# A change to a kernel

A Trainium2 kernel in raw Bass. Each change is traced through the code before it is run; then its result is given, and at the end why.

## The inputs

From the reference program:

~~~python
D_MODEL = 1024
BATCH = 1
SEQ = 1024
DEPTH = 2
CHUNK = 64
N_EVEN = (DEPTH + 1) // 2
N_ODD = DEPTH // 2
RMS_EPS = 1e-6
L2_EPS = 1e-6
F32 = jnp.float32
BRANCH_WIDTH = D_MODEL // 2
MIX_WIDTH = 2 * BRANCH_WIDTH
GDN_HEAD_DIM = 128
GDN_HEADS = BRANCH_WIDTH // GDN_HEAD_DIM
GDN_CONV = 4
SWA_HEAD_DIM = 64
SWA_Q_HEADS = BRANCH_WIDTH // SWA_HEAD_DIM
SWA_KV_HEADS = SWA_Q_HEADS // 4
SWA_KV_WIDTH = SWA_KV_HEADS * SWA_HEAD_DIM
SWA_WINDOW = 128
SWA_WINDOW_CHUNKS = SWA_WINDOW // CHUNK
REL_BUCKETS = 32
REL_MAX_DIST = SWA_WINDOW
S5_GROUP = 16
S5_GROUPS = BRANCH_WIDTH // S5_GROUP
S5_STATE = 64
RWKV_HEAD_DIM = 64
RWKV_HEADS = BRANCH_WIDTH // RWKV_HEAD_DIM
RWKV_DECAY_LORA = 64
RWKV_A_LORA = 64
RWKV_GN_EPS = 64e-5
RWKV_SHIFT_WIDTH = 3 * BRANCH_WIDTH + RWKV_DECAY_LORA + RWKV_A_LORA
EVEN_SIZES = (3 * BRANCH_WIDTH, GDN_HEADS, GDN_HEADS, BRANCH_WIDTH, BRANCH_WIDTH, SWA_KV_WIDTH, SWA_KV_WIDTH, BRANCH_WIDTH)
EVEN_COLS = sum(EVEN_SIZES)
~~~

The reference program's inputs, by name, type and shape:

~~~text
x: float32 [1, 1024, 1024]
even_norm: float32 [1, 1024]
even_w_in: float32 [1, 1024, 3336]
gdn_conv_w: float32 [1, 4, 1536]
gdn_a_log: float32 [1, 4]
gdn_dt_bias: float32 [1, 4]
gdn_out_norm: float32 [1, 128]
swa_q_norm: float32 [1, 64]
swa_k_norm: float32 [1, 64]
swa_sinks: float32 [1, 8]
even_w_out: float32 [1, 1024, 1024]
rel_bias: float32 [32, 8]
odd_norm: float32 [1, 1024]
odd_w_in: float32 [1, 1024, 3200]
s5_lambda_re: float32 [1, 32, 64]
s5_lambda_im: float32 [1, 32, 64]
s5_log_step: float32 [1, 32]
s5_b_re: float32 [1, 32, 64, 16]
s5_b_im: float32 [1, 32, 64, 16]
s5_c_re: float32 [1, 32, 16, 64]
s5_c_im: float32 [1, 32, 16, 64]
s5_d: float32 [1, 512]
s5_w_glu: float32 [1, 512, 1024]
rwkv_mu: float32 [1, 1664]
rwkv_w0: float32 [1, 512]
rwkv_w2: float32 [1, 64, 512]
rwkv_a0: float32 [1, 512]
rwkv_a2: float32 [1, 64, 512]
rwkv_k_k: float32 [1, 512]
rwkv_k_a: float32 [1, 512]
rwkv_r_k: float32 [1, 8, 64]
rwkv_ln_w: float32 [1, 512]
rwkv_ln_b: float32 [1, 512]
odd_w_out: float32 [1, 1024, 1024]
~~~

## The kernel

This version passes the check below. Parts that the changes do not touch are left out, as marked.

~~~python
from contextlib import ExitStack
import math
import numpy as np
import concourse.bass as bass
from concourse import mybir
F32 = mybir.dt.float32
F32R = mybir.dt.float32r
I32 = mybir.dt.int32
ALU = mybir.AluOpType
ACT = mybir.ActivationFunctionType
AX = mybir.AxisListType.X
D, T, P = 1024, 1024, 128
KT = D // P
NT = T // P
W = D // 2
WB = W // P
# ... lines 17 to 30 left out
C_PARAM = C_SUM2 + 63
# ... lines 32 to 54 left out
    for at, n, scale, eps in ((0, 8, 1, 64 * RMS_EPS), (8, 2, 1 / 64, RMS_EPS), (10, 4, 128, 128 * L2_EPS), (14, 4, 1, L2_EPS)):
# ... lines 56 to 62 left out
class Core:
    def __init__(self, nc, ctx):
        self.nc, self.ctx = nc, ctx
        self.taken = []
        self.output_stored = [nc.alloc_semaphore(name=f"output_stored{i}") for i in range(3)]
        ctx.enter_context(nc.allow_non_contiguous_dma(reason="per-channel vectors"))
        self.base = -(-nc.sbuf_base // 64) * 64
        self.areas = [(lo, hi, nc.alloc_sbuf_tensor_at(name, [P, hi - lo], F32, offset=self.base + 4 * lo))
                      for name, lo, hi in AREAS]
        self.ps = ctx.enter_context(nc.psum_tensor("banks", [P, 8, 512], F32))
    def sem(self, name, kept=False):
        handle = self.nc.alloc_semaphore(name=name)
        if not kept:
            self.taken.append(handle)
        return handle
    def old_sems(self):
        old, self.taken = self.taken, []
        return old
    def clear(self, pool, old):
        for handle in old:
            pool.sem_clear(handle)
    def release(self, old):
        for handle in old:
            self.nc.release_semaphore(handle)
# ... lines 87 to 92 left out
    def at(self, col, shape, rows=(0, P)):
        n = int(np.prod(shape))
        (lo, area), = [(lo, area) for lo, hi, area in self.areas if lo <= col and col + n <= hi]
        v = area[rows[0]:rows[1], col - lo:col - lo + n]
        if len(shape) == 1:
            return v
        names = "abcd"[:len(shape)]
        return v.rearrange(f"p ({' '.join(names)}) -> p {' '.join(names)}", **{x: s for x, s in zip(names[1:], shape[1:])})
A_CST = 0
# ... lines 102 to 104 left out
A_BIG = 4224
A_F = [20608 + 4096 * i for i in range(7)]
A_T = 49280
# ... lines 108 to 112 left out
        self.eng, self.sem, self.n = eng, sem, 0
# ... lines 114 to 120 left out
def three_passes(nc, out, w, x, start, stop):
    nc.tensor.matmul(out, w[0], x[1], start=start, stop=False)
    nc.tensor.matmul(out, w[1], x[0], start=False, stop=False)
    return nc.tensor.matmul(out, w[0], x[0], start=False, stop=stop)
def norm_transpose(co, tag, src, gain, ahead, first=False):
# ... lines 126 to 132 left out
    ident = co.at(A_CST + C_ID, (P,))
    loaded = [co.sem(f"{tag}_loaded{i}") for i in range(4)]
# ... lines 135 to 140 left out
        def _(sp):
            for i in range(NT):
                if i >= 4:
                    sp.wait_ge(turned, 2 * (i - 3))
                sp.dma_start(ring[i % 4], src[i * P:(i + 1) * P, :]).then_inc(loaded[i % 4], 16)
                if i == 0:
                    sp.dma_start(gn, gain.rearrange("(k p) -> p k", p=P)).then_inc(gained, 16)
            for to, what, sem in ahead:
                sp.dma_start(to, what).then_inc(sem, 16)
# ... lines 150 to 203 left out
        def _(pool):
            for n in range(0, 2 * NT, 2):
                pool.wait_ge(high, n + 1)
                nc.gpsimd.tensor_tensor(part(xl, n), tmp[n % 4], part(xh, n).bitcast(F32), ALU.subtract).then_inc(low_even, 1)
# ... lines 208 to 223 left out
def project_ahead(co, tag, w, blocks, small=None):
    co.weights_in = [co.sem(f"{tag}_w{i}") for i in range(3)]
    co.small_in = co.sem(f"{tag}_small_in")
    loads = [(weight_slot(co, n), w[:, blocks[n][0]:blocks[n][0] + P].rearrange("(k p) n -> p k n", p=P), co.weights_in[n]) for n in range(3)]
# ... lines 228 to 237 left out
def side_by_side(co, *programs):
# ... lines 239 to 241 left out
        def _(sp):
            in_turn(sp, *of("sync"))
        @block.tensor
        def _(pe):
            in_turn(pe, *of("tensor"))
        @block.gpsimd
        def _(pool):
            in_turn(pool, *of("gpsimd"))
        @block.scalar
        def _(act):
            in_turn(act, *of("scalar"))
        @block.vector
        def _(dve):
            in_turn(dve, *of("vector"))
# ... lines 256 to 264 left out
def project(co, tag, w, blocks, conv_w=None, small=None, mu=None, also=None, beside=None, glu=None):
    nc = co.nc
    xh, xl = co.xt
    NW = 3
    wr = [weight_slot(co, i) for i in range(NW)]
    wh, wl = co.w_parts
# ... lines 271 to 277 left out
    loaded, small_in = co.weights_in, co.small_in
    narrow = co.at(A_F[4] + 3072, (T,), (0, 8))
    spilled, gate_in = ([co.sem(f"{tag}_{x}{i}") for i in range(2)] for x in ("spilled", "gate_in"))
    cw_in, cw_half, high, low, small_high, small_low, multiplied, evacuated, convolved, tanhed, finished, small_done, small_taken, small_turned, small_out, pads, dch = (
# ... lines 282 to 285 left out
    for n, (_, kind, _) in enumerate(blocks):
# ... lines 287 to 298 left out
    co.u_spilled = spilled
    with nc.Block() as block:
# ... lines 301 to 322 left out
        def _(pe):
# ... lines 324 to 331 left out
            for n in range(NB):
# ... lines 333 to 342 left out
                if n in glu_no:
                    if glu_no[n] == 0:
                        pe.wait_ge(glu["low"], WB)
                    for k in range(WB):
                        for part in range(2):
                            for h in range(2):
                                hs, kw = slice(h * 512, (h + 1) * 512), WB * part + k
                                last = three_passes(nc, co.ps[:, 4 * part + 2 * (n % 2) + h, :], (wh[n % 2][:, kw, :], wl[n % 2][:, kw, :]),
                                                    (glu["x"][0][k][:, hs], glu["x"][1][k][:, hs]), k == 0, k == WB - 1)
                else:
                    for h in range(2):
                        hs = slice(h * 512, (h + 1) * 512)
# ... lines 355 to 360 left out
        def _(pool):
            aside = Beside(beside, "gpsimd", pool)
            for r in raw:
                nc.gpsimd.memset(r[:, 0:4], 0.0).then_inc(pads, 1)
            if small is not None:
                pool.wait_ge(small_high, 1)
                nc.gpsimd.tensor_tensor(sl.rearrange("p k n -> p (k n)"), wsmall, sh.rearrange("p k n -> p (k n)").bitcast(F32), ALU.subtract).then_inc(small_low, 1)
            for n in range(NB):
                pool.wait_ge(high, n + 1)
                nc.gpsimd.tensor_tensor(wl[n % 2], wr[n % NW], wh[n % 2].bitcast(F32), ALU.subtract).then_inc(low, 1)
                aside.upto(n)
        @block.scalar
        def _(act):
# ... lines 374 to 400 left out
            for n, (col, kind, dst) in enumerate(blocks):
# ... lines 402 to 407 left out
                else:
                    free_slot(n)
                    act.wait_ge(multiplied, n + 1)
                    if kind in ("turned", "turned_gate"):
                        to, mine = by_chunk(out), mine.rearrange("p h (c j) -> p (h c) j", j=SC8)
                    else:
                        to = out.rearrange("p (h t) -> p h t", h=2)
# ... lines 415 to 484 left out
def norm_blocks(co, tag, items, params, fetch=(), ahead=(), beside=None):
    nc = co.nc
    R, Q = 32, T // 4
    sq = [co.at(A_T + 1024 * i, (T,)) for i in range(3)]
    rows = co.at(A_T + 2048, (Q,))
    high, low = co.row_parts
    scale, eps = (co.at(A_CST + C_PARAM + 2 * params + i, (1,)) for i in range(2))
# ... lines 492 to 496 left out
    paired, squared, summed, rooted, inverted, high_r, low_r, spread, normed, gated, fetched = (co.sem(f"{tag}_{x}") for x in (
        "paired", "squared", "summed", "rooted", "inverted", "high_r", "low_r", "spread", "normed", "gated", "fetched"))
    hs = [slice(512 * h, 512 * h + 512) for h in range(2)]
# ... lines 500 to 503 left out
            def _(sp):
                for dst, src, sem in ahead:
                    sp.dma_start(dst, src).then_inc(sem, 16)
                for dst, src in fetch:
                    sp.dma_start(dst, src).then_inc(fetched, 16)
                if fetch:
                    sp.wait_ge(fetched, 16 * len(fetch))
        @block.scalar
        def _(act):
            for n, item in enumerate(items):
                if n >= 3:
                    act.wait_ge(summed, n - 2)
                nc.scalar.activation(sq[n % 3], item[0], ACT.Square).then_inc(squared, 1)
            act.wait_ge(summed, N)
            nc.scalar.activation(rows, co.ps[:, 0, 0:Q], ACT.Sqrt, bias=eps, scale=scale).then_inc(rooted, 1)
            act.wait_ge(inverted, 1)
            for q, (_, of) in enumerate(quarters):
                nc.scalar.activation(high[:, of], rows, ACT.Copy, scale=own_quarter[:, q:q + 1]).then_inc(high_r, 1)
            if beside:
                beside["scalar"](act)
        @block.gpsimd
        def _(pool):
            for n in gates:
                pool.wait_ge(squared, n + 1)
                nc.gpsimd.tensor_tensor(items[n][0], items[n][0], items[n][3], ALU.mult).then_inc(gated, 1)
            if beside:
                beside["gpsimd"](pool)
# ... lines 531 to 572 left out
def invert(co, tag, store, at, narrow=False, pace=lambda t: t):
# ... lines 574 to 588 left out
    def gpsimd(pool):
        yield pace(0)
        nc.gpsimd.memset(v, 0.0).then_inc(cleared, 1)
        pool.wait_ge(cleared, 1)
        nc.gpsimd.memset(strided(v, 0, (B + 1, B)), 1.0).then_inc(cleared, 1)
        yield pace(34)
        pool.wait_ge(x_ready, 1)
        nc.gpsimd.memset(x11[0:32, :, 32:64], 0.0).then_inc(zeroed, 1)
# ... lines 597 to 725 left out
    return dict(gpsimd=gpsimd, vector=vector, scalar=scalar, tensor=tensor)
def gdn_gates(co, a_log, dt_bias):
# ... lines 728 to 736 left out
    loaded, on_act, on_dve, on_pe, dch = (co.sem(f"gate_{x}") for x in ("loaded", "on_act", "on_dve", "on_pe", "dch"))
    with nc.Block() as block:
        @block.sync
        def _(sp):
            sp.dma_start(dtb, dt_bias.rearrange("(o h) -> o h", o=1).to_broadcast([P, HG])).then_inc(loaded, 16)
            sp.dma_start(alog, a_log.rearrange("(o h) -> o h", o=1).to_broadcast([P, HG])).then_inc(loaded, 16)
# ... lines 743 to 776 left out
        def _(pe):
            pe.wait_ge(on_dve, 3)
            nc.tensor.matmul(co.ps[:, 0, 0:N], co.at(A_CST + C_UT0, (P,)), g, start=True, stop=True).then_inc(on_pe, 1)
            nc.tensor.matmul(co.ps[:, 1, 0:N], co.at(A_CST + C_ONE, (P,)), g, start=True, stop=True).then_inc(on_pe, 1)
def gdn_chunks(co):
# ... lines 782 to 786 left out
    ident = co.at(A_CST + C_ID, (P,))
# ... lines 788 to 793 left out
    cumulated, products, clipped, decayed, grown, masked, qkd, n_made, q_scaled, turned, k_out, v_out, sliced, dch = (
# ... lines 795 to 874 left out
        def _(pool):
            for c in range(NT):
                ct = slice(c * P, (c + 1) * P)
                pool.wait_ge(decayed, c + 1)
                if c:
                    pool.wait_ge(n_made, c)
                nc.gpsimd.tensor_tensor(di, dt2(co), incl, ALU.mult).then_inc(masked, 1)
                nc.gpsimd.tensor_tensor(ds, dt2(co), strict, ALU.mult).then_inc(masked, 1)
                pool.wait_ge(grown, c + 1)
                pool.wait_ge(products, c + 1)
                nc.gpsimd.tensor_tensor(q[:, :, ct], q[:, :, ct], eg, ALU.mult).then_inc(q_scaled, 1)
# ... lines 886 to 900 left out
        def _(pool):
            nc.gpsimd.memset(S, 0.0).then_inc(zeroed, 1)
# ... lines 903 to 955 left out
        def _(act):
            for c in range(NT):
                for pair in range(2):
                    n = 2 * c + pair
                    act.wait_ge(vn_made, n + 1)
                    if c:
                        act.wait_ge(outs, n - 1)
                    nc.scalar.activation(VN[:, 2 * pair:2 * pair + 2, :], bank(1, pair), ACT.Copy).then_inc(vn_out, 1)
                for pair in range(2):
                    act.wait_ge(outs, 2 * c + pair + 1)
                    nc.scalar.activation(o[:, 2 * pair:2 * pair + 2, c * P:(c + 1) * P], bank(2, pair), ACT.Copy).then_inc(o_out, 1)
def bias_beside(co, rel_bias, early):
# ... lines 968 to 971 left out
    co.skew = nc.dram_tensor("bias_by_query", (heads, 64 * 192), F32, kind="Internal").ap()
    tabled, hotted, tabulated, skewed = (co.sem(f"bias_{x}") for x in ("tabled", "hotted", "tabulated", "skewed"))
    def sync(sp):
        yield 3
        sp.dma_start(rb, rel_bias).then_inc(tabled, 16)
        loads = early(sp)
# ... lines 978 to 989 left out
    def tensor(pe):
        yield 3
        pe.wait_ge(tabled, 16)
        nc.tensor.matmul(co.ps[0:heads, 7, 0:192], rb, co.at(A_CST + C_HOT, (192,), (0, 32)), start=True, stop=True).then_inc(hotted, 1)
    def vector(dve):
        yield 4
        dve.wait_ge(hotted, 1)
        nc.vector.tensor_copy(table, co.ps[0:heads, 7, 0:192]).then_inc(tabulated, 1)
    return dict(sync=sync, tensor=tensor, vector=vector)
def swa_prepare(co, sinks):
    nc = co.nc
    kd, vw, bias, bias0 = swa_views(co)
# ... lines 1002 to 1005 left out
    with nc.Block() as block:
        @block.sync
        def _(sp):
            for h in range(2):
                sp.dma_start(kd[64 * h:64 * h + 64, 1 - h, 64:], kb[64 - 64 * h:128 - 64 * h, :]).then_inc(moved, 16)
            for h in range(2):
                slid = co.skew.rearrange("(b h) z -> h b z", h=2)[h][:, 63:63 + 64 * 191].rearrange("b (q x) -> q b x", x=191)
                sp.dma_start(bias[64 * h:64 * h + 64, :, :], slid[:, :, 0:P]).then_inc(biased, 16)
            sp.wait_ge(moved, 16 * 4)
        @block.gpsimd
        def _(pool):
            nc.gpsimd.memset(vbp[:, 0:64], 0.0).then_inc(padded, 1)
            nc.gpsimd.memset(kd[:, :, 0:64], 0.0).then_inc(padded, 1)
        @block.tensor
        def _(pe):
            pe.wait_ge(padded, 1)
            for n in range(NC):
                last = nc.tensor.transpose(co.ps[:, 2 + n // 4, (n % 4) * P:(n % 4 + 1) * P], vbp[:, 64 * n:64 * n + P], co.at(A_CST + C_ID, (P,)))
            last.then_inc(turned, 1)
        @block.scalar
        def _(act):
            for h in range(2):
                act.dma_start(sink[64 * h:64 * h + 64, :], sinks.rearrange("(o b h) -> h o b", o=1, h=2)[h].to_broadcast([64, WB])).then_inc(moved, 16)
            act.wait_ge(turned, 1)
            nc.scalar.activation(vw.rearrange("p (b n) d -> p b (n d)", b=4), co.ps[:, 2:6, :], ACT.Copy).then_inc(vout, 1)
        @block.vector
        def _(dve):
            for h in range(2):
                nc.vector.tensor_copy(kd[64 * h:64 * h + 64, h, 64:], kb[64 * h:64 * h + 64, :]).then_inc(out1, 1)
            nc.vector.memset(bias0[:, :, 0:64], NEG).then_inc(out1, 1)
            dve.wait_ge(biased, 32)
            nc.vector.tensor_copy(bias0[:, :, 64:P], bias[:, :, 64:P]).then_inc(out1, 1)
def swa_views(co):
    kd = co.at(A_BIG + 8192, (2, T + 64))
    vw = co.at(A_BIG + 8192 + 2176, (16, P))
    bias = co.at(A_BIG + 8192 + 2176 + 2048, (WB, P))
    bias0 = co.at(A_BIG + 8192 + 2176 + 2048 + 512, (WB, P))
    return kd, vw, bias, bias0
def swa_attend(co, zb):
    nc = co.nc
    kd, vw, bias, bias0 = swa_views(co)
    qb = co.at(A_F[3], (WB, T))
    sink = co.at(A_MISC + 564, (WB,))
    ident = co.at(A_CST + C_ID, (P,))
# ... lines 1050 to 1054 left out
    scored, maxed, inverted, shifted, powered, normed, turned, pt_out, mixed, gated, dch = (
        co.sem(f"swa_{x}") for x in ("scored", "maxed", "inverted", "shifted", "powered", "normed", "turned", "pt_out", "mixed", "gated", "dch"))
# ... lines 1057 to 1059 left out
    with nc.Block() as block:
        @block.tensor
        def _(pe):
# ... lines 1063 to 1075 left out
            for n in range(steps):
# ... lines 1077 to 1085 left out
                if n >= 2:
                    pe.wait_ge(gated, n - 1)
# ... lines 1088 to 1095 left out
                last.then_inc(mixed, 1)
        @block.vector
        def _(dve):
            link = Chain(dve, dch)
            def gate(n):
                dve.wait_ge(mixed, n + 1)
                z = zb[:, :, C * 64 * n:C * 64 * (n + 1)].rearrange("p b (c t) -> p b c t", c=C)
                nc.vector.tensor_tensor(z, z, co.ps[:, 6 + n % 2, :].rearrange("p (c b t) -> p b c t", b=WB, c=C), ALU.mult).then_inc(gated, 1)
            def first(n):
# ... lines 1105 to 1116 left out
                nc.vector.tensor_tensor(of_chunks(es[i]), sink_c, of_chunks(mx[i]), ALU.subtract).then_inc(maxed, 1)
# ... lines 1118 to 1130 left out
        def _(pool):
            def shift(n):
                pool.wait_ge(maxed, n + 1)
                nc.gpsimd.tensor_tensor(sc[n % 3], sc[n % 3], bc(mx[n % 3], P), ALU.subtract).then_inc(shifted, 1)
            shift(0)
            for n in range(steps):
                if n + 1 < steps:
                    shift(n + 1)
                pool.wait_ge(inverted, n + 1)
                nc.gpsimd.tensor_tensor(sc[n % 3], sc[n % 3], bc(sm[n % 3], P), ALU.mult).then_inc(normed, 1)
        @block.scalar
        def _(act):
            def power(n):
                act.wait_ge(shifted, n + 1)
                nc.scalar.activation(es[n % 3], es[n % 3], ACT.Exp).then_inc(powered, 1)
                nc.scalar.activation(sc[n % 3], sc[n % 3], ACT.Exp).then_inc(powered, 1)
            power(0)
            for n in range(steps):
                if n + 1 < steps:
                    power(n + 1)
                if n >= 2:
                    act.wait_ge(mixed, n - 1)
# ... lines 1153 to 1226 stand in the diff
    co.xt = [co.rounded(f"xt_{n}", A_BIG + 8192 * i, (KT, T)) for i, n in enumerate(("hi", "lo"))]
    co.w_parts = [[co.rounded(f"w_{n}{i}", A_F[5] + 3072 + 2048 * m + 1024 * i, (KT, P)) for i in range(2)] for m, n in enumerate(("hi", "lo"))]
    co.small_parts = [co.rounded(f"wsmall_{n}", A_MISC + 704 + 64 * i, (KT, 8)) for i, n in enumerate(("hi", "lo"))]
    co.row_parts = [co.rounded(f"rows_{n}", A_T + 1024 * i, (T,)) for i, n in enumerate(("hi", "lo"))]
    co.hot_r = co.rounded("one_hot", A_MISC + 832, (32,))
    co.pairs_r = co.rounded("pairs", A_T + 3072, (5, P))
    co.eps_at = {RMS_EPS: A_MISC + 568, GN_EPS: A_MISC + 569, 128 * L2_EPS: A_MISC + 570, 64 * RMS_EPS: A_MISC + 571}
    with nc.Block() as block:
        @block.sync
        def _(sp):
            sp.dma_start(co.at(A_CST, (C_ALL,)), cst).then_inc(co.constants_in, 16)
        @block.gpsimd
        def _(pool):
            for eps, col in co.eps_at.items():
                nc.gpsimd.memset(co.at(col, (1,)), eps).then_inc(set_, 1)
def even_layer(co, a, x, dst):
    nc = co.nc
    q, k, v, qb = ([co.at(A_F[i] + T * b, (T,)) for b in range(WB)] for i in range(4))
    za, zb = ([co.at(A_F[i] + T * b, (T,)) for b in range(WB)] for i in (5, 6))
# ... lines 1246 to 1249 left out
    zg = nc.dram_tensor("even_gates", (2 * WB, P, T), F32, kind="Internal").ap()
# ... lines 1251 to 1253 left out
    blocks += [(EVEN["zb"] + P * b, "gate", zg[WB + b]) for b in range(WB)]
    small = (EVEN["beta"], 2 * HG, co.at(A_MISC + 192, (NT, 2 * HG)))
    qn, kn, on = (co.at(A_MISC + 560 + i, (1,)) for i in range(3))
# ... lines 1257 to 1261 left out
    norm_transpose(co, "en", x, a["even_norm"][0], project_ahead(co, "ep", a["even_w_in"][0], blocks, small) + gains, first=True)
    project(co, "ep", a["even_w_in"][0], blocks, conv_w=a["gdn_conv_w"][0], small=small, also=(gains_in, 16 * len(gains)), beside=bias_beside(co, a["rel_bias"], s5_early(co, a)))
    norm_blocks(co, "eq", [(x_, 64, qn, None) for x_ in qb] + [(kb, 64, kn, None)] + [(x_, 128, 1.0, None) for x_ in q + k], 0,
                fetch=[(zb[b], zg[WB + b]) for b in range(WB)] + [(za[b], zg[b]) for b in range(WB)])
    swa_prepare(co, a["swa_sinks"][0])
    swa_attend(co, co.at(A_F[6], (WB, T)))
    gdn_gates(co, a["gdn_a_log"][0], a["gdn_dt_bias"][0])
    gdn_chunks(co)
    side_by_side(co, invert(co, "gi", store_slot(co, 0), GDN_INVERT))
    gdn_state(co)
# ... lines 1272 to 1279 stand in the diff
TP1 = 6.28125
TP2 = float(np.float32(np.floor((TWO_PI - TP1) * 2 ** 21) / 2 ** 21))
TP3 = TWO_PI - TP1 - TP2
MAGIC = 12582912.0
def complex_product(nc, link, out, x, y, t):
    tt = nc.vector.tensor_tensor
    tt(t[0], x[0], y[0], ALU.mult)
    link(tt(t[1], x[1], y[1], ALU.mult))
    link(tt(out[0], t[0], t[1], ALU.subtract))
# ... lines 1289 to 1302 left out
        self.before = [[whole[:, 0:2, :], whole[:, 2:4, :]], half]
# ... lines 1304 to 1320 left out
def s5_early(co, a):
    s = co.s5 = S5(co)
    co.s5_loaded, co.b_in, co.d_in = (co.sem(f"s5_{x}", kept=True) for x in ("loaded", "b_in", "d_in"))
    def sync(sp):
        yield 4
        sp.dma_start(s.lam_re, a["s5_lambda_re"][0].rearrange("(a g) p -> g p a", g=2)).then_inc(co.s5_loaded, 16)
        yield 6
        sp.dma_start(s.lam_im, a["s5_lambda_im"][0].rearrange("(a g) p -> g p a", g=2)).then_inc(co.s5_loaded, 16)
        for i, name in enumerate(("re", "im")):
            yield 14 + 2 * i
            sp.dma_start(s.braw[i], a[f"s5_b_{name}"][0].rearrange("(a g) p c -> (g p) a c", g=2)).then_inc(co.b_in, 16)
        yield 18
        for g in range(2):
            sp.dma_start(s.log_step[64 * g:64 * g + 64, :], a["s5_log_step"][0].rearrange("(o a g) -> g o a", o=1, g=2)[g].to_broadcast([64, NPAIR])).then_inc(co.s5_loaded, 16)
        sp.dma_start(s.dcol, a["s5_d"][0].rearrange("(b p) -> p b", p=P)).then_inc(co.d_in, 16)
    return sync
def s5_ahead(co, a):
    co.c_in = co.sem("s5_c_in")
    return [(co.s5.cnat[i][:, :, d, :], a[f"s5_c_{name}"][0].rearrange("g c p -> (g c) p").rearrange("(n q) p -> q n p", q=P), co.c_in)
            for i, name in enumerate(("re", "im")) for d in range(2)]
def s5_beside(co, a, u5, y5, ahead):
# ... lines 1342 to 1344 left out
    (dt, ar, ai, mag, mag8, sn, cs, lbre, lbim, den, fre, fim, k_, r_, t1, t2, u0, u1, n0, n1) = (s.small(i) for i in range(20))
    lre, lim, ls = s.lam_re, s.lam_im, s.log_step
    ident = co.at(A_CST + C_ID, (P,))
# ... lines 1348 to 1354 left out
    def sync(sp):
# ... lines 1356 to 1377 left out
        for dst, src in ahead:
            sp.dma_start(dst, src).then_inc(ahead_in, 16)
        yield 29
        sp.wait_ge(ahead_in, 16 * len(ahead))
    def gpsimd(pool):
        yield 4
        pool.wait_ge(ck_made, 1)
        for t in s.toep:
            nc.gpsimd.memset(t, 0.0).then_inc(zeroed, 1)
    def scalar(act):
# ... lines 1388 to 1392 left out
        nc.scalar.activation(mag8, ar, ACT.Exp, scale=8.0).then_inc(grown, 1)
# ... lines 1394 to 1396 left out
        def take_bp(i):
            for n in range(4):
                act.wait_ge(bp_turned, 4 * i + n + 1)
                nc.scalar.activation(s.bpt[n][i], co.ps[:, 4 + n, :].rearrange("p (a t) -> p a t", a=4), ACT.Copy).then_inc(bp_taken, 1)
        def place(b):
# ... lines 1402 to 1405 left out
            for g in range(2):
                nc.scalar.activation(kst[:, :, g, :], co.ps[0:SCH, 4 + g, :].rearrange("p (m t) -> p m t", m=4), ACT.Copy).then_inc(k_out, 1)
# ... lines 1408 to 1536 left out
    def vector(dve):
# ... lines 1538 to 1599 left out
        for at, powers in ((4, (1, 2, 4)), (5, (8, 16)), (6, (32,)), (7, (64,))):
# ... lines 1601 to 1653 left out
        def low_of(b):
            dve.wait_ge(high, b + 1)
            tt(s.y_low[b], s.y[b], s.y_high[b].bitcast(F32), ALU.subtract).then_inc(low, 1)
# ... lines 1657 to 1679 left out
    return dict(sync=sync, gpsimd=gpsimd, scalar=scalar, tensor=tensor, vector=vector), dict(x=(s.y_high, s.y_low), low=low)
LOGW = -math.exp(-0.5)
class R7:
    def __init__(self, co, half):
# ... lines 1684 to 1686 left out
        at = A_F[5] if half else A_F[0]
        self.kk, self.b = co.at(at, (2, T)), co.at(at + 2048, (2, T))
        self.zd = co.at(A_F[6] + 2048 * half, (2, T))
        self.bon = co.at(A_BIG + 13568 if half else A_F[4] + 1024, (2, T))
        self.wa = co.at(A_F[4], (T,))
        self.cols = {n: co.at(m + 600 + 4 * i, (WB,)) for i, n in enumerate(("w0", "a0", "k_k", "k_a", "omka", "r_k", "ln_w", "ln_b"))}
        self.scale = co.at(m + 640 + 16 * half, (2, NT))
        self.lw, self.g, self.centred, self.late = ([co.at(A_BIG + 4096 + 2048 * i + 1024 * j, (T,)) for j in range(2)] for i in range(4))
        self.w2a2 = co.at(A_EARLY, (W,))
        self.rk1 = [co.at(A_BIG + 15872 + P * i, (P,)) for i in range(2)]
        self.n_st = co.at(A_BIG + 4096 * half, (NT * 4, P))
        self.blocks = co.at(R7_INVERT[half]["blocks"], (NT * 4, 32))
        self.ring = [co.at(A_BIG + 9216 + 1536 * i, (4, 3, P)) for i in range(2)]
def r7_ahead(co, a):
    x = R7(co, 0)
    col = lambda ap: ap.rearrange("(b p) -> p b", p=P)
    return [(x.cols[n], src) for n, src in (
# ... lines 1704 to 1713 stand in the diff
    nc = co.nc
    half, Q = x.half, T // 4
    c_ = lambda n, j: x.cols[n][:, x.b0 + j:x.b0 + j + 1]
    (started, halved, made, tanhed, rated, mixed, kk_raw, squared, summed, rooted, inverted, high_r, low_r, spread, normed, paired, scanned, centred, shifted,
     e0_out, e2_out, e1_out, formed, bonus, bout, b_rated, used, zeroed, pairs_made, kept, sliced, dch) = (co.sem(f"r7p{half}_{y}") for y in (
         "started", "halved", "made", "tanhed", "rated", "mixed", "kk_raw", "squared", "summed", "rooted", "inverted", "high_r", "low_r", "spread", "normed",
         "paired", "scanned", "centred", "shifted", "e0_out", "e2_out", "e1_out", "formed", "bonus", "bout", "b_rated", "used", "zeroed", "pairs_made",
         "kept", "sliced", "dch"))
# ... lines 1722 to 1725 left out
    sq = [co.at(A_T + 1024 * j, (T,)) for j in range(2)]
# ... lines 1727 to 1729 left out
    scale, eps = (co.at(A_CST + C_PARAM + 4 + i, (1,)) for i in range(2))
    own_quarter = co.at(A_CST + C_QUARTER, (4,))
    quarters = [(slice(32 * q, 32 * q + 32), slice(Q * q, Q * q + Q)) for q in range(4)]
    strict = co.at(A_CST + C_M4 + P, (P,)).bitcast(I32)
    def tensor(pe):
# ... lines 1735 to 1762 left out
        for j in range(2):
            if j:
                pe.wait_ge(bout, 1)
            for h in range(2):
                hs = slice(512 * h, 512 * h + 512)
# ... lines 1768 to 1770 left out
        for c in range(NT):
# ... lines 1772 to 1777 left out
            if c >= 3:
                pe.wait_ge(kept, c - 2)
# ... lines 1780 to 1783 left out
    def scalar(act):
# ... lines 1785 to 1787 left out
        for j in range(2):
            yield 1 + 7 * j
            for part, (out, bias) in enumerate(((x.lw[j], "w0"), (x.b[:, j, :], "a0"))):
                act.wait_ge(made, 2 * j + part + 1)
                nc.scalar.activation(out, wide(2 * j + part), ACT.Tanh, bias=c_(bias, j), scale=0.5).then_inc(tanhed, 1)
            act.wait_ge(tanhed, 2 * j + 1)
            nc.scalar.activation(x.lw[j], x.lw[j], ACT.Copy, bias=LOGW / 2, scale=LOGW / 2).then_inc(rated, 1)
            act.wait_ge(tanhed, 2 * j + 2)
            nc.scalar.activation(x.b[:, j, :], x.b[:, j, :], ACT.Copy, bias=0.5, scale=0.5).then_inc(mixed, 1)
            act.wait_ge(mixed, 2 * j + 1)
            nc.scalar.activation(x.late[j], x.b[:, j, :], ACT.Identity, bias=c_("omka", j), scale=c_("k_a", j)).then_inc(mixed, 1)
            nc.scalar.activation(x.kk[:, j, :], x.k[:, j, :], ACT.Copy, scale=c_("k_k", j)).then_inc(kk_raw, 1)
            nc.scalar.activation(sq[j], x.k[:, j, :], ACT.Square, scale=c_("k_k", j)).then_inc(squared, 1)
        yield 9
        act.wait_ge(summed, 2)
        nc.scalar.activation(rows, banks(1)[:, 0, 0:Q], ACT.Sqrt, bias=eps, scale=scale).then_inc(rooted, 1)
        for j in range(2):
            if j:
                yield d + 13
                act.wait_ge(inverted, 1)
                for q, (_, of) in enumerate(quarters):
                    nc.scalar.activation(high[:, of], rows, ACT.Copy, scale=own_quarter[:, q:q + 1]).then_inc(high_r, 1)
# ... lines 1810 to 1815 left out
            nc.scalar.activation(x.centred[j], x.centred[j], ACT.Exp, scale=-1.0).then_inc(e1_out, 1)
            nc.scalar.activation(x.late[j], x.late[j], ACT.Exp).then_inc(e2_out, 1)
        for c0, c1 in ((0, 3), (3, 6), (6, 8)):
            yield d + 31 + c1
            act.wait_ge(kept, c1)
            for b in range(4):
                own = slice(32 * b, 32 * b + 32)
                nc.scalar.activation(x.blocks[own, 4 * c0:4 * c1, :], x.n_st[own, 4 * c0:4 * c1, 32 * b:32 * b + 32], ACT.Copy).then_inc(sliced, 1)
    def gpsimd(pool):
# ... lines 1825 to 1827 left out
        for j in range(2):
# ... lines 1829 to 1831 left out
            nc.gpsimd.tensor_tensor(x.late[j], x.centred[j], x.lw[j], ALU.subtract).then_inc(shifted, 1)
        for j in range(2):
            yield d + 17 + 2 * j
            pool.wait_ge(normed, j + 1)
            nc.gpsimd.tensor_tensor(x.b[:, j, :], x.b[:, j, :], x.kk[:, j, :], ALU.mult).then_inc(b_rated, 1)
# ... lines 1837 to 1888 left out
        for q, (_, of) in enumerate(quarters):
# ... lines 1890 to 1915 left out
    return dict(tensor=tensor, scalar=scalar, gpsimd=gpsimd, vector=vector)
def r7_state(co, x):
# ... lines 1918 to 1920 left out
    ident = co.at(A_CST + C_ID, (P,))
    tok = [[co.at(A_T + 384 * (2 * j + i), (3, P)) for i in range(2)] for j in range(2)]
    S, R, SA = (co.at(A_T + 1536 + 256 * i, (2, P)) for i in range(3))
    zeroed, turned, tok_out, pairs_made, kept, rs, r_out, solved, sa_out, ys, y_out, grown, added, updated = (
        co.sem(f"r7s{half}_{y}") for y in ("zeroed", "turned", "tok_out", "pairs_made", "kept", "rs", "r_out", "solved", "sa_out", "ys", "y_out", "grown", "added", "updated"))
# ... lines 1926 to 1929 left out
    def gpsimd(pool):
        yield -1
        nc.gpsimd.memset(S, 0.0).then_inc(zeroed, 1)
    def tensor(pe):
# ... lines 1934 to 1939 left out
        def pairs(c, j):
            ct = slice(c * P, (c + 1) * P)
            for a, rows in enumerate(halves):
                h = 2 * j + a
                if c or j:
                    pe.wait_ge(kept, 4 * c + h - 1)
# ... lines 1946 to 1954 left out
        for c in range(NT):
# ... lines 1956 to 1959 left out
            pe.wait_ge(kept, 4 * c + 4)
# ... lines 1961 to 1998 left out
    def vector(dve):
        def keep(c, j):
            if c >= 2:
                dve.wait_ge(ys, c - 1)
            for h in (2 * j, 2 * j + 1):
                dve.wait_ge(pairs_made, 4 * c + h + 1)
                nc.vector.copy_predicated(x.ring[c % 2][:, h, :, :], mask, scores(h).rearrange("p (s t) -> p s t", s=3)).then_inc(kept, 1)
# ... lines 2006 to 2008 left out
        for c in range(NT):
# ... lines 2010 to 2019 left out
            for d in halves:
                nc.vector.tensor_tensor(S[d, :, d], S[d, :, d], solve[d, :, d], ALU.add).then_inc(added, 1)
            for h, d in enumerate(halves):
                dve.wait_ge(added, 2 * c + h + 1)
                nc.vector.tensor_tensor(S[d, :, d], S[d, :, d], bc(x.scale[d, :, c], 64), ALU.mult).then_inc(updated, 1)
# ... lines 2025 to 2027 left out
    def scalar(act):
        def take(c, j):
# ... lines 2030 to 2032 left out
            nc.scalar.activation(tok[j][c % 2], turns.rearrange("p (i t) -> p i t", i=3), ACT.Copy).then_inc(tok_out, 1)
# ... lines 2034 to 2036 left out
        for c in range(NT):
# ... lines 2038 to 2044 left out
            nc.scalar.activation(SA, solve, ACT.Copy, scale=-1.0).then_inc(sa_out, 1)
            yield 10 * c + 8
            act.wait_ge(ys, c + 1)
            nc.scalar.activation(x.kk[:, :, c * P:(c + 1) * P], out, ACT.Copy).then_inc(y_out, 1)
# ... lines 2049 to 2051 left out
    return dict(gpsimd=gpsimd, tensor=tensor, vector=vector, scalar=scalar)
def gates_of(co, gates):
    gates_in = co.sem("r7_gates_in")
    def sync(sp):
        yield 0
        for half in range(2):
            x = R7(co, half)
            for j in range(2):
                sp.dma_start(x.zd[:, j, :], gates[WB + x.b0 + j]).then_inc(gates_in, 16)
# ... lines 2061 to 2125 stand in the diff
    nc = co.nc
    u5 = nc.dram_tensor("u_by_chunk", (W, SC8, P), F32, kind="Internal").ap()
    y5 = nc.dram_tensor("y_by_chunk", (W, SC8, P), F32, kind="Internal").ap()
    zg = nc.dram_tensor("odd_gates", (2 * WB, P, T), F32, kind="Internal").ap()
    oc = nc.dram_tensor("s5_out", (WB, P, T), F32, kind="Internal").ap()
    r, k, v, zc = ([co.at(A_F[i] + T * b, (T,)) for b in range(WB)] for i in (1, 2, 3, 0))
    at = lambda name, b: ODD[name] + P * b
    blocks = [(at("u", b), "turned", u5[b * P:(b + 1) * P, :, :].rearrange("p j c -> p (j c)")) for b in range(WB)]
    blocks += [(at("zc", b), "turned_gate", zg[b]) for b in range(WB)] + [(at("zd", b), "gate", zg[WB + b]) for b in range(WB)]
    blocks += [(at("r", b), "shift", r[b]) for b in range(WB)] + [(ODD["wa"], "shift", co.at(A_F[4], (T,)))]
    blocks += [(at("k", b), "shift", k[b]) for b in range(WB)] + [(at("v", b), "shift", v[b]) for b in range(3)]
    blocks += [(P * b, "glu", oc[b]) for b in range(WB)] + [(at("v", 3), "shift", v[3])]
    norm_transpose(co, "on", x, a["odd_norm"][0], project_ahead(co, "op", a["odd_w_in"][0], blocks) + s5_ahead(co, a))
    s5, gelu = s5_beside(co, a, u5, y5, r7_ahead(co, a))
    project(co, "op", a["odd_w_in"][0], blocks, mu=a["rwkv_mu"][0], beside=s5,
            glu=dict(w=a["s5_w_glu"][0], gate=zg, x=gelu["x"], low=gelu["low"]))
    first, second = R7(co, 0), R7(co, 1)
# ... lines 2143 to 2155 stand in the diff
          "rwkv_a2", "rwkv_k_k", "rwkv_k_a", "rwkv_r_k", "rwkv_ln_w", "rwkv_ln_b", "odd_w_out"]
def build(nc, a, cst, out):
    with ExitStack() as ctx:
        co = Core(nc, ctx)
        h = nc.dram_tensor("h_between_layers", (T, D), F32, kind="Internal").ap()
        start(co, cst)
        even_layer(co, a, a["x"][0], h)
        odd_layer(co, a, h, out[0])
def kernel(**inputs):
# ... lines 2165 to 2171 left out
    out = nc.dram_tensor("out", (1, T, D), F32, kind="ExternalOutput").ap()
# ... lines 2173 to 2175 left out
~~~

## The check

Each version is built for the chip and then run in the instruction-level simulator with its race detector on. The run must end, and the outputs must be finite and agree with the reference within bounds. A version can fail by a data race, a semaphore race, a deadlock, NaN or inf, wrong values, a read of memory that it has not written, or a refusal by the build. The simulator fills memory that was never written with NaN and refuses most reads of bytes that still belong to an earlier tile. The race detector takes semaphore waits and drains, with what follows from them, as order. Queue order serves between TensorE's matmuls and transposes, except in the row-tile case below; on another engine it does not order a compute instruction's write after an earlier compute instruction's read, whatever the distance. It also counts as data races, when nothing orders them, two engines on one PSUM bank and 32-partition quadrant, reads included; two matmuls from different row tiles of one tiling mode into one bank and quadrant; and two Pool instructions in which different Q7 cores both read or both write the same 16 partitions, the cores being counted from each operand's start partition. A wait on an engine's compute instruction covers its earlier compute instructions. Most reads of SBUF or PSUM bytes last written under another tensor's name are refused, padding included.

## Change 1, to the kernel above

~~~diff
--- before.py
+++ after.py
@@ -1153,74 +1153,89 @@
                 for c in range(C):
                     act.wait_ge(turned, C * n + c + 1)
                     nc.scalar.activation(pt[n % 2][:, WB * c:WB * c + WB, :], banks(4)[:, WB * c:WB * c + WB, :], ACT.Copy).then_inc(pt_out, 1)
-def project_out(co, tag, w, mixed, hi_at, lo_at, res, dst, stored, ahead=None):
+def project_out(co, tag, w, mixed, hi_at, lo_at, res, dst, stored, fetched=False, fetch=(), early=KT, ready=None):
     nc = co.nc
     mh, ml = ([co.rounded(f"{tag}_{n}{k}", at[k], (T,)) for k in range(KT)] for n, at in (("mh", hi_at), ("ml", lo_at)))
     wh, wl = co.xt
     wr = [co.at(A_F[4] + 1024 * i, (D,)) for i in range(3)]
     rr = [co.at(A_T + 1024 * i, (D,)) for i in range(3)]
-    old = co.old_sems()
-    loaded = ahead or [co.sem(f"{tag}_w{i}") for i in range(3)]
+    loaded = fetched or [co.sem(f"{tag}_w{i}") for i in range(3)]
     resin = [co.sem(f"{tag}_r{i}") for i in range(3)]
-    high_w, high_m, low_w, low_m, multiplied, added = (co.sem(f"{tag}_{x}") for x in ("high_w", "high_m", "low_w", "low_m", "multiplied", "added"))
-    with nc.Block() as block:
-        @block.sync
-        def _(sp):
+    mixed_in = [co.sem(f"{tag}_mixed_in{i}") for i in range(len(fetch))]
+    high_w, high_m, low_w, low_m, multiplied, added = (
+        co.sem(f"{tag}_{x}") for x in ("high_w", "high_m", "low_w", "low_m", "multiplied", "added"))
+    base = 20 if early < KT else 0
+    def sync(sp):
+        yield 0
+        for k in range(3):
+            if not fetched:
+                sp.dma_start(wr[k], w[k * P:(k + 1) * P, :]).then_inc(loaded[k], 16)
+            if k < len(fetch):
+                sp.dma_start(*fetch[k]).then_inc(mixed_in[k], 16)
+        for k in range(3, len(fetch)):
+            sp.dma_start(*fetch[k]).then_inc(mixed_in[k], 16)
+        for k in range(3):
+            sp.dma_start(rr[k], res[k * P:(k + 1) * P, :]).then_inc(resin[k], 16)
+        for k in range(3, KT):
+            sp.wait_ge(low_w, k - 2)
+            sp.dma_start(wr[k % 3], w[k * P:(k + 1) * P, :]).then_inc(loaded[k % 3], 16)
+        for t in range(NT):
+            sp.wait_ge(added, t + 1)
+            sp.dma_start(dst[t * P:(t + 1) * P, :], rr[t % 3]).then_inc(stored[t % 3], 16)
+            if t + 3 < NT:
+                sp.wait_ge(stored[t % 3], 16 * (t // 3 + 1))
+                sp.dma_start(rr[t % 3], res[(t + 3) * P:(t + 4) * P, :]).then_inc(resin[t % 3], 16)
+        for i in range(3):
+            sp.wait_ge(stored[i], 16 * len(range(i, NT, 3)))
+    def scalar(act):
+        for k in range(KT):
+            yield 5 + 2.5 * k if k < early else base + k
+            if k < len(fetch):
+                act.wait_ge(mixed_in[k], 16)
+            if k == early:
+                act.wait_ge(*ready)
+            nc.scalar.activation(mh[k], mixed[k], ACT.Copy).then_inc(high_m, 1)
+            act.wait_ge(loaded[k % 3], 16 * (k // 3 + 1))
+            nc.scalar.activation(wh[:, k, :], wr[k % 3], ACT.Copy).then_inc(high_w, 1)
+    def gpsimd(pool):
+        for k in range(KT):
+            yield 5 + 2.5 * k if k < early else base + k
+            pool.wait_ge(high_m, k + 1)
+            nc.gpsimd.tensor_tensor(ml[k], mixed[k], mh[k].bitcast(F32), ALU.subtract).then_inc(low_m, 1)
+    def tensor(pe):
+        def products(t, k):
+            ts_ = slice(t * P, (t + 1) * P)
+            for h in range(2):
+                hs = slice(h * 512, (h + 1) * 512)
+                last = three_passes(nc, co.ps[:, 2 * (t % 4) + h, :], (mh[k][:, ts_], ml[k][:, ts_]), (wh[:, k, hs], wl[:, k, hs]), k == 0, k == KT - 1)
+            if k == KT - 1:
+                last.then_inc(multiplied, 1)
+        for k in range(KT):
+            yield 8 + 3.5 * k if k < early else base + 2 + k
+            if k == early:
+                pe.wait_ge(*ready)
+                for k_ in range(early):
+                    products(3, k_)
+            pe.wait_ge(low_m, k + 1)
+            pe.wait_ge(low_w, k + 1)
+            for t in range(3 if k < early < KT else 4):
+                products(t, k)
+        yield base + 40
+        for t in range(4, NT):
+            pe.wait_ge(added, t - 3)
             for k in range(KT):
-                if k >= 3:
-                    sp.wait_ge(low_w, k - 2)
-                if k >= 3 or ahead is None:
-                    sp.dma_start(wr[k % 3], w[k * P:(k + 1) * P, :]).then_inc(loaded[k % 3], 16)
-                if k < 3:
-                    sp.dma_start(rr[k], res[k * P:(k + 1) * P, :]).then_inc(resin[k], 16)
-            for t in range(NT):
-                sp.wait_ge(added, t + 1)
-                sp.dma_start(dst[t * P:(t + 1) * P, :], rr[t % 3]).then_inc(stored[t % 3], 16)
-                if t + 3 < NT:
-                    sp.wait_ge(stored[t % 3], 16 * (t // 3 + 1))
-                    sp.dma_start(rr[t % 3], res[(t + 3) * P:(t + 4) * P, :]).then_inc(resin[t % 3], 16)
-            for i in range(3):
-                sp.wait_ge(stored[i], 16 * len(range(i, NT, 3)))
-        @block.scalar
-        def _(act):
-            for k in range(KT):
-                nc.scalar.activation(mh[k], mixed[k], ACT.Copy).then_inc(high_m, 1)
-                act.wait_ge(loaded[k % 3], 16 * (k // 3 + 1))
-                nc.scalar.activation(wh[:, k, :], wr[k % 3], ACT.Copy).then_inc(high_w, 1)
-        @block.gpsimd
-        def _(pool):
-            for k in range(KT):
-                pool.wait_ge(high_m, k + 1)
-                nc.gpsimd.tensor_tensor(ml[k], mixed[k], mh[k].bitcast(F32), ALU.subtract).then_inc(low_m, 1)
-            co.clear(pool, old)
-        @block.tensor
-        def _(pe):
-            def products(t, k):
-                ts_ = slice(t * P, (t + 1) * P)
-                for h in range(2):
-                    hs = slice(h * 512, (h + 1) * 512)
-                    last = three_passes(nc, co.ps[:, 2 * (t % 4) + h, :], (mh[k][:, ts_], ml[k][:, ts_]), (wh[:, k, hs], wl[:, k, hs]), k == 0, k == KT - 1)
-                if k == KT - 1:
-                    last.then_inc(multiplied, 1)
-            for k in range(KT):
-                pe.wait_ge(low_m, k + 1)
-                pe.wait_ge(low_w, k + 1)
-                for t in range(4):
-                    products(t, k)
-            for t in range(4, NT):
-                pe.wait_ge(added, t - 3)
-                for k in range(KT):
-                    products(t, k)
-        @block.vector
-        def _(dve):
-            for k in range(KT):
-                dve.wait_ge(high_w, k + 1)
-                nc.vector.tensor_tensor(wl[:, k, :], wr[k % 3], wh[:, k, :].bitcast(F32), ALU.subtract).then_inc(low_w, 1)
-            for t in range(NT):
-                dve.wait_ge(multiplied, t + 1)
-                dve.wait_ge(resin[t % 3], 16 * (t // 3 + 1))
-                nc.vector.tensor_tensor(rr[t % 3], rr[t % 3], co.ps[:, 2 * (t % 4):2 * (t % 4) + 2, :].rearrange("p b n -> p (b n)"), ALU.add).then_inc(added, 1)
-    co.release(old)
+                products(t, k)
+    def vector(dve):
+        for k in range(KT):
+            yield (6, 9.5, 11, 15.5)[k] if k < early < KT else base + k
+            dve.wait_ge(high_w, k + 1)
+            nc.vector.tensor_tensor(wl[:, k, :], wr[k % 3], wh[:, k, :].bitcast(F32), ALU.subtract).then_inc(low_w, 1)
+        yield base + 40
+        for t in range(NT):
+            dve.wait_ge(multiplied, t + 1)
+            dve.wait_ge(resin[t % 3], 16 * (t // 3 + 1))
+            nc.vector.tensor_tensor(rr[t % 3], rr[t % 3], co.ps[:, 2 * (t % 4):2 * (t % 4) + 2, :].rearrange("p b n -> p (b n)"), ALU.add).then_inc(added, 1)
+    return dict(sync=sync, scalar=scalar, gpsimd=gpsimd, tensor=tensor, vector=vector)
 def start(co, cst):
     nc = co.nc
     co.constants_in, set_ = co.sem("constants"), co.sem("epsilons")
@@ -1272,8 +1287,9 @@
     w_in = [co.sem(f"eout_w{k}", kept=True) for k in range(3)]
     norm_blocks(co, "eo", [(x_, 128, on, za_) for x_, za_ in zip(v, za)], 1,
                 ahead=[(co.at(A_F[4] + 1024 * k, (D,)), a["even_w_out"][0][k * P:(k + 1) * P, :], sem) for k, sem in enumerate(w_in)])
-    project_out(co, "eout", a["even_w_out"][0], v + zb,
-                [A_F[0] + 1024 * k for k in range(KT)], [A_F[2] + 1024 * k for k in range(KT)], x, dst, [co.sem(f"eout_stored{i}", kept=True) for i in range(3)], ahead=w_in)
+    out_stored = [co.sem(f"eout_stored{i}", kept=True) for i in range(3)]
+    side_by_side(co, clearing(co, at=100), project_out(co, "eout", a["even_w_out"][0], v + zb, [A_F[0] + 1024 * k for k in range(KT)], [A_F[2] + 1024 * k for k in range(KT)],
+                                                       x, dst, out_stored, fetched=w_in))
 SG, SP, SCH, SC8 = 32, 64, 16, 8
 NPAIR = SG // 2
 TWO_PI = 2 * math.pi
@@ -1704,10 +1720,10 @@
         ("w0", col(a["rwkv_w0"][0])), ("a0", col(a["rwkv_a0"][0])), ("k_k", col(a["rwkv_k_k"][0])), ("k_a", col(a["rwkv_k_a"][0])),
         ("r_k", a["rwkv_r_k"][0].rearrange("(b h) d -> (h d) b", h=2)), ("ln_w", col(a["rwkv_ln_w"][0])), ("ln_b", col(a["rwkv_ln_b"][0])))] + [
         (x.w2a2[0:64, :], a["rwkv_w2"][0]), (x.w2a2[64:128, :], a["rwkv_a2"][0])]
-def clearing(co):
+def clearing(co, at=-2):
     old = co.old_sems()
     def gpsimd(pool):
-        yield -2
+        yield at
         co.clear(pool, old)
     return dict(gpsimd=gpsimd, old=old)
 def r7_prepare(co, x, d):
@@ -2061,65 +2077,56 @@
         sp.wait_ge(gates_in, 16 * 4)
     co.gates_in = gates_in
     return dict(sync=sync)
-def out_ahead(co, loads, ahead):
-    zc_in = co.sem("zc_in")
-    def sync(sp):
-        yield 0
-        for dst, src, sem in ahead:
-            sp.dma_start(dst, src).then_inc(sem, 16)
-        for dst, src in loads:
-            sp.dma_start(dst, src).then_inc(zc_in, 16)
-        sp.wait_ge(zc_in, 16 * len(loads))
-    return dict(sync=sync)
-def r7_finish(co, x, gated=None):
+def r7_finish(co, x, gated, at, first_bank, pace):
     nc = co.nc
     half = x.half
     y = x.kk.rearrange("p j (g v) -> p (j g) v", v=64)
-    sq = co.at(A_BIG, (32, 64))
-    yt = [co.at(A_BIG + 2048 + 1024 * j, (T,)) for j in range(2)]
+    sq = co.at(at, (32, 64))
+    yt = [co.at(at + 2048 + 1024 * j, (T,)) for j in range(2)]
     mean, var, rs = (co.at(A_MISC + 680 + 32 * i, (32,)) for i in range(3))
     ident = co.at(A_CST + C_ID, (P,))
     summed, rooted, normed, turned, mapped, done, dch = (co.sem(f"r7n{half}_{y_}") for y_ in ("summed", "rooted", "normed", "turned", "mapped", "done", "dch"))
     c_ = lambda n, j: x.cols[n][:, x.b0 + j:x.b0 + j + 1]
+    co.finish_done = done
     def vector(dve):
         link = Chain(dve, dch)
-        yield 5
+        yield pace(0)
         link(nc.vector.tensor_reduce(mean, y, AX, ALU.add))
         link(nc.vector.tensor_scalar(mean, mean, 1.0 / 64, None, ALU.mult))
-        yield 8
+        yield pace(2)
         link(nc.vector.tensor_tensor(y, y, bc(mean, 64), ALU.subtract))
-        yield 15
+        yield pace(4)
         link(nc.vector.tensor_tensor(sq, y, y, ALU.mult))
-        yield 18
+        yield pace(5.5)
         nc.vector.tensor_reduce(var, sq, AX, ALU.add).then_inc(summed, 1)
-        yield 25
+        yield pace(8)
         dve.wait_ge(rooted, 1)
         link(nc.vector.reciprocal(rs, rs))
         nc.vector.tensor_tensor(y, y, bc(rs, 64), ALU.mult).then_inc(normed, 1)
         for j in range(2):
-            yield 45 + 20 * j
+            yield pace(13 + 4 * j)
             dve.wait_ge(mapped, j + 1)
             link(nc.vector.tensor_tensor(yt[j], yt[j], x.bon[:, j, :], ALU.add))
-            yield 48 + 20 * j
+            yield pace(14 + 4 * j)
             if gated is not None:
                 dve.wait_ge(*gated)
             nc.vector.tensor_tensor(x.r[:, j, :], x.zd[:, j, :], yt[j], ALU.mult).then_inc(done, 1)
     def scalar(act):
-        yield 20
+        yield pace(7)
         act.wait_ge(summed, 1)
         nc.scalar.activation(rs, var, ACT.Sqrt, bias=co.at(co.eps_at[GN_EPS], (1,)), scale=1.0 / 64).then_inc(rooted, 1)
         for j in range(2):
-            yield 40 + 20 * j
+            yield pace(12.4 + 4 * j)
             act.wait_ge(turned, j + 1)
-            nc.scalar.activation(yt[j], co.ps[:, 0:2, :].rearrange("p h t -> p (h t)"), ACT.Identity, bias=c_("ln_b", j), scale=c_("ln_w", j)).then_inc(mapped, 1)
+            nc.scalar.activation(yt[j], co.ps[:, first_bank:first_bank + 2, :].rearrange("p h t -> p (h t)"), ACT.Identity, bias=c_("ln_b", j), scale=c_("ln_w", j)).then_inc(mapped, 1)
     def tensor(pe):
         for j in range(2):
-            yield 35 + 20 * j
+            yield pace(10 + 5 * j)
             pe.wait_ge(normed, 1)
             if j:
                 pe.wait_ge(mapped, 1)
             for c in range(NT):
-                last = nc.tensor.transpose(co.ps[:, c // 4, (c % 4) * P:(c % 4 + 1) * P], x.kk[:, j, c * P:(c + 1) * P], ident)
+                last = nc.tensor.transpose(co.ps[:, first_bank + c // 4, (c % 4) * P:(c % 4 + 1) * P], x.kk[:, j, c * P:(c + 1) * P], ident)
             last.then_inc(turned, 1)
     return dict(vector=vector, scalar=scalar, tensor=tensor)
 def odd_layer(co, a, x, dst):
@@ -2143,13 +2150,10 @@
     side_by_side(co, clearing(co), r7_prepare(co, first, 0))
     side_by_side(co, clearing(co), invert(co, "ri0", first.n_st, R7_INVERT[0], narrow=True), r7_prepare(co, second, 33))
     side_by_side(co, clearing(co), r7_state(co, first), invert(co, "ri1", second.n_st, R7_INVERT[1], narrow=True, pace=lambda t: 1.5 * t))
-    side_by_side(co, clearing(co), gates_of(co, zg), r7_state(co, second), r7_finish(co, first, gated=(co.gates_in, 64)))
-    w_out = a["odd_w_out"][0]
-    w_in = [co.sem(f"oout_w{i}", kept=True) for i in range(3)]
-    ahead = [(co.at(A_F[4] + 1024 * i, (D,)), w_out[i * P:(i + 1) * P, :], sem) for i, sem in enumerate(w_in)]
-    side_by_side(co, clearing(co), r7_finish(co, second), out_ahead(co, [(zc[b], oc[b]) for b in range(WB)], ahead))
-    project_out(co, "oout", w_out, zc + r,
-                [A_F[2] + 1024 * k for k in range(KT)], [A_F[0] + 1024 * k for k in range(KT)], x, dst, co.output_stored, ahead=w_in)
+    side_by_side(co, clearing(co), gates_of(co, zg), r7_state(co, second), r7_finish(co, first, (co.gates_in, 64), A_BIG, 0, lambda t: 5 + 3.4 * t))
+    side_by_side(co, clearing(co, at=100), r7_finish(co, second, None, A_BIG + 4096, 6, lambda t: t),
+                 project_out(co, "oout", a["odd_w_out"][0], zc + r, [A_F[2] + 1024 * k for k in range(KT)], [A_F[0] + 1024 * k for k in range(KT)], x, dst,
+                             co.output_stored, fetch=[(zc[b], oc[b]) for b in range(WB)], early=WB, ready=(co.finish_done, 2)))
 INPUTS = ["x", "even_norm", "even_w_in", "gdn_conv_w", "gdn_a_log", "gdn_dt_bias", "gdn_out_norm", "swa_q_norm", "swa_k_norm",
           "swa_sinks", "even_w_out", "rel_bias", "odd_norm", "odd_w_in", "s5_lambda_re", "s5_lambda_im", "s5_log_step",
           "s5_b_re", "s5_b_im", "s5_c_re", "s5_c_im", "s5_d", "s5_w_glu", "rwkv_mu", "rwkv_w0", "rwkv_w2", "rwkv_a0",
~~~

### Trace

1. Hunks in order.
- `project_out` becomes a dict of generators. `ahead` becomes `fetched`. `fetch`, `early` and `ready` are new, as are the sems `mixed_in`, and the sync order changes. For `k < early` only t = 0..2 is multiplied (banks 0..5). t = 3 (banks 6, 7) catches up at `k == early`.
- `even_layer`: `out_stored` is allocated first, then `side_by_side(clearing(at=100), project_out(..., fetched=w_in))`.
- `clearing` gets a time `at`.
- `out_ahead` is removed. `r7_finish` gets `at`, `first_bank` and `pace`, and sets `co.finish_done`.
- `odd_layer`: the first finish has new times. The second finish uses A_BIG+4096 and banks 6, 7, and shares its block with `project_out`, with `early=4`, `ready=(done, 2)`.

2. Even call. `early` = KT = 8, so `base` = 0, `k == early` is never true, and `3 if k < early < KT else 4` gives 4 for every k. DVE's tuple is not indexed, because `k < 8 < 8` is false. The only engine with two programs is Pool: low parts at 5..22.5, clears at 100. The weights in `wr[0..2]` come with `w_in`, allocated `kept=True`, and so does `out_stored`; `old_sems` therefore takes neither. Sync loads k = 3 after `low_w` 1, as the removed code did. The arithmetic is unchanged, so this closes.

3. Argument order in the odd call: `clearing` runs first and takes the old handles. `r7_finish` then allocates `done` and sets `co.finish_done`, and `project_out` reads it after that. `done` is incremented once for each j, so 2 is its final value. Could a cleared handle be waited on in this block? `gates_in` is old, but `gated` is None here. `done`, `loaded`, `resin` and `mixed_in` are all new. Closed. The release of the old handles is in left-out lines of `side_by_side`, which already served `clearing`.

4. Waits lost with `out_ahead`: `zc_in` ordered the load of zc, and the three w loads carried `w_in`. Now act does `act.wait_ge(mixed_in[k], 16)` for k = 0..3 before it reads `mixed[k]`. Pool reads `mixed[k]` only after `high_m` k+1, which follows that wait. Each sem has one DMA, so 16 means fully landed. `loaded[k % 3]` reaches 16, 32, 48; its second DMA is issued after `low_w` k-2, which follows act's wait and use of the first. No two DMAs in flight share a sem.

5. SBUF of the shared block, odd. `mh` is A_F[2]..A_F[4], and `ml` is A_F[0]..A_F[2] in place over zc and r. `wr` is A_F[4]..+3072, `rr` A_T..+3072, `wh[k]` A_BIG+1024k, `wl[k]` A_BIG+8192+1024k. The second finish uses kk at A_F[5]..+2048, zd at A_F[6]+2048, sq at A_BIG+4096..6144, yt at A_BIG+6144..8192, bon at A_BIG+13568..15616, and A_MISC columns.
- k = 0..3: `wh` ends at A_BIG+4096, where sq begins. `wl` covers +8192..12288, below bon. `wr` ends before A_F[5]. There is no overlap.
- k = 4..7: `wh[4]` overwrites sq and `wl[5]` (+13312..14336) reaches bon.

6. Is the k = 4 overwrite ordered? Act does `if k == early: act.wait_ge(*ready)` before `mh[4]` and `wh[4]`. The second `done` is DVE's last finish instruction, and a wait on it covers DVE's earlier reads of sq, yt and bon. DVE writes `wl[4..7]` after `high_w` 5..8, which follow act's wait, so even its own earlier bon read is ordered by semaphore. Act's own yt write (`mapped` 2) was awaited by DVE before `done` 2. Closed.

7. r as an input: `mixed[4..7]` is r[0..3]. r[0] and r[1] should come from the first finish, in the previous block, and r[2], r[3] from the second, before `done` 2. The definition of `x.r` is in left-out lines, but act reads none of the four before `ready`. The A_F[1] bytes under `ml[4..7]` are written by Pool after `high_m` 5..8.

8. Names: the fetched zc is written and read through `co.at`. `wh`, `wl`, `mh`, `ml` are written before PE reads them under the same rounded names. The finish reads kk, zd, bon, sq and yt, none of which the rounded tensors touch before `ready`. Closed.

9. PSUM. t = 0..2 gives `2 * (t % 4) + h` = 0..5, and the transposes use banks 6 and 7. Act reads 6 and 7 after `turned`, and PE's second set waits `mapped` 1. `products(3, 0)` starts on 6 and 7 after `ready`, and `done` 2 implies DVE saw `mapped` 2. The open accumulation groups are in 0..5, and per the Trainium skill's PSUM page a start clears only its own 2 KiB bank, so the transposes in 6, 7 disturb none. For t = 3, k runs 0..3 in catch-up, then 4..7, with `start` at k = 0 once. `mh`, `ml`, `wh`, `wl` of k = 0..3 are still intact then, having separate slots per k.

10. Can the merged queues deadlock? Taking the times as merge order:
- act: P0 5, rooted 7, P1 7.5, P2 10, mapped1 12.4, P3 12.5, mapped2 16.4, P4 24.
- DVE: summed 5.5, D0 6, normed 8, D1 9.5, D2 11, yt 13/14, D3 15.5, yt 17/18, D4 24.
- PE: T0 8, turned1 10, T1 11.5, turned2 and T2 15, T3 18.5, T4 26.

P3 needs `wr[0]` reloaded after D0. Mapped1 needs turned1, which needs normed and T0, hence D0; D0 needs P0. Turned2 needs mapped1 and T1 (D1). T2 needs D2, which needs P2, before mapped1. Whichever of the two at 15 goes first, neither waits on the other. D3 needs P3; mapped2 needs turned2. P4 needs `done` 2, which needs mapped2. P7's load waits `low_w` 5, from D4. No cycle.

11. Tail: at 60 DVE waits `multiplied` 1, raised at k = 7, t = 0. PE t = 4 waits `added` 1 before reusing banks 0, 1, and t = 7 waits `added` 4 before reusing 6, 7. `rr[0]` is reloaded after `stored` 16, and t = 3 waits `resin[0]` 32. Pool clears at 100, after its eight subtractions. Closed.

12. First finish in the previous block: `pace` 5+3.4t gives summed 23.7, rooted 28.8, normed 32.2, turned 39/56, mapped 47.2/60.8, and DVE 49.2/62.8. Each wait is later than its producer. Addresses and banks are those of before. The times in `r7_state` are mostly left out; if its own waits also point backwards in time, no cycle can form, but that part is unverified.

13. Weighing: the riskiest accesses are the writes to `wh[4]`, `wl[5]` and banks 6, 7 over the second finish's data. `act.wait_ge(*ready)` and `pe.wait_ge(*ready)` close them. The remaining doubt is the unseen merge with `r7_state`. No fault was found, so the forecast is a pass.

Verdict before the run: it passes the check (chance of passing: 88 in 100).

### Result

The version passed the check. It also gave the right result on a Trainium2 chip.

## Why change 1 passed

A near version failed with a semaphore race:

~~~text
SemaphoreRace: Activation (I-12148) waits for semaphore $184 oout_mixed_in >= 16, which can be met by SP (I-11631) (incremented it to 16) and also by SP (I-11636) (incremented it to 64): on hardware the wait may pass after either.
~~~

From that version to this one:

~~~diff
--- before.py
+++ after.py
@@ -1162,6 +1162,7 @@
     loaded = fetched or [co.sem(f"{tag}_w{i}") for i in range(3)]
     resin = [co.sem(f"{tag}_r{i}") for i in range(3)]
-    mixed_in, high_w, high_m, low_w, low_m, multiplied, added = (
-        co.sem(f"{tag}_{x}") for x in ("mixed_in", "high_w", "high_m", "low_w", "low_m", "multiplied", "added"))
+    mixed_in = [co.sem(f"{tag}_mixed_in{i}") for i in range(len(fetch))]
+    high_w, high_m, low_w, low_m, multiplied, added = (
+        co.sem(f"{tag}_{x}") for x in ("high_w", "high_m", "low_w", "low_m", "multiplied", "added"))
     base = 20 if early < KT else 0
     def sync(sp):
@@ -1171,7 +1172,7 @@
                 sp.dma_start(wr[k], w[k * P:(k + 1) * P, :]).then_inc(loaded[k], 16)
             if k < len(fetch):
-                sp.dma_start(*fetch[k]).then_inc(mixed_in, 16)
-        for to, what in fetch[3:]:
-            sp.dma_start(to, what).then_inc(mixed_in, 16)
+                sp.dma_start(*fetch[k]).then_inc(mixed_in[k], 16)
+        for k in range(3, len(fetch)):
+            sp.dma_start(*fetch[k]).then_inc(mixed_in[k], 16)
         for k in range(3):
             sp.dma_start(rr[k], res[k * P:(k + 1) * P, :]).then_inc(resin[k], 16)
@@ -1191,5 +1192,5 @@
             yield 5 + 2.5 * k if k < early else base + k
             if k < len(fetch):
-                act.wait_ge(mixed_in, 16 * (k + 1))
+                act.wait_ge(mixed_in[k], 16)
             if k == early:
                 act.wait_ge(*ready)
~~~

The easiest place to break was the load of `zc` moved into the shared block. `out_ahead` ended with `sp.wait_ge(zc_in, 16 * len(loads))`, a wait for the full total of all its loads. Now ScalarE consumes `mixed[0]` to `mixed[3]` one by one while the loads may still be in flight.

This version gives each load its own semaphore: `sp.dma_start(*fetch[k]).then_inc(mixed_in[k], 16)`, met by `act.wait_ge(mixed_in[k], 16)`. Only one DMA can bring each to 16.

The near version put four DMAs on one `mixed_in` and waited for `16 * (k + 1)`. Its message names the first threshold: `oout_mixed_in >= 16` can be met by I-11631 or by I-11636, whose increment makes 64, the fourth load's total. Waits for 32 and 48 were likely ambiguous too; a wait for 64 needs all four.

The deciding rule stands in the message and in the Trainium skill's DMA page: DMAs from one issuer do not complete in order, each of up to 16 engines posts its own increment, and a shared semaphore can reach a partial threshold before the earlier load has landed. So the near fault is a real hazard on a chip, though that version's chip behaviour is not run.

The later overwrites of the finish's data are held by `act.wait_ge(*ready)` and `pe.wait_ge(*ready)`, with `ready` at `done` 2.

The trace in hindsight. The forecast was right. Step 4 decided it: it names one DMA per `mixed_in` semaphore, and that `loaded` has no two DMAs in flight at once. Steps 6 and 9 close the overwrites and banks 6 and 7.

Step 13 ranked `wh[4]`, `wl[5]` and banks 6 and 7 as riskiest; the near failure lay in the load semaphores of step 4.

Steps 3 (the release of handles), 7 (where `x.r` lies) and 12 (times in `r7_state`) rested on left-out lines. The pass settles for the simulator the merge with `r7_state` and the placement of `r`, and the chip result was right as well.

To carry over. When a wait for the total of several DMAs is split into a wait per load, check that each partial threshold can be met only by its own DMA: one semaphore per load in flight.
